# A change to a kernel

A Trainium2 kernel in raw Bass. Each change is traced through the code before it is run; then its result is given, and at the end why.

## The inputs

From the reference program:

~~~python
D_MODEL = 1024
BATCH = 1
SEQ = 512
DEPTH = 1
CHUNK = 64
Q_BLOCK = 128
HEAD_DIM = 64
N_DIFF_HEADS = 4
N_SB_HEADS = 8
DIFF_WIDTH = N_DIFF_HEADS * 2 * HEAD_DIM
SB_WIDTH = N_SB_HEADS * HEAD_DIM
MIX_WIDTH = DIFF_WIDTH + SB_WIDTH
IN_WIDTH = 3 * MIX_WIDTH
D_FF = 4 * D_MODEL
ROPE_THETA = 10000.0
NORM_EPS = 1e-6
N_MOD = 6
DEPTH_2 = 2
N_MIXERS = 2
EXPAND = 2
D_INNER = EXPAND * D_MODEL
CONV_WIDTH = 31
CONV_IN_PROJ = 3 * D_INNER
RET_HEADS = 4
RET_QK_DIM = D_MODEL // RET_HEADS
RET_V_DIM = D_INNER // RET_HEADS
RET_IN_PROJ = 2 * RET_HEADS * RET_QK_DIM + 2 * D_INNER
CHUNK_2 = 128
ROPE_BASE = 10000.0
EPS = 1e-6
N_CONV_LAYERS = (DEPTH_2 + 1) // 2
N_RET_LAYERS = DEPTH_2 // 2
_first_inputs = second_inputs
_narrow_inputs = second_inputs
M_HEADS = 8
M_DQK = 64
M_DV = 128
M_QK = M_HEADS * M_DQK
M_V = M_HEADS * M_DV
M_CONV = 4
S_HEADDIM = 64
S_INNER = D_MODEL
S_HEADS = S_INNER // S_HEADDIM
S_GROUPS = 4
S_STATE = 128
S_CONV = 4
D_FF_3 = 2752
FFN_CONV = 3
def setup_inputs(seed=0):
    out = dict(first_inputs(seed))
    for name, value in second_inputs(seed + 1).items():
        if name != "x":
            out[name + "_2"] = value
    for name, value in third_inputs(seed + 2).items():
        if name != "x":
            out[name + "_3"] = value
    return out
def setup_inputs(seed=0):
    import zlib
    import numpy as np
    out = dict(_drawn_inputs(seed))
    spreads = {}
    factors = {'mix_norm_g': 3.235, 'lambda_q1': 5.858, 'lambda_k2': 8.0, 'diff_subln_g': 4.43}
    for name, (base, spread) in spreads.items():
        noise = np.random.default_rng([zlib.crc32(name.encode()), seed]).standard_normal(out[name].shape)
        drawn = base * np.exp(spread * noise) if base else spread * noise
        out[name] = __import__('jax').numpy.asarray(drawn.astype(out[name].dtype))
    for name, factor in factors.items():
        out[name] = (out[name] * factor).astype(out[name].dtype)
    return out
~~~

## The kernel

This version passes the check below. Parts that the changes do not touch are left out, as marked.

~~~python
import math
from contextlib import ExitStack, contextmanager
import concourse.bass as bass
import numpy as np
from concourse import mybir
F32 = mybir.dt.float32
F32R = mybir.dt.float32r
I32 = mybir.dt.int32
ALU = mybir.AluOpType
ACT = mybir.ActivationFunctionType
AX_X = mybir.AxisListType.X
ds = bass.ds
P = 128
S = 512
NB = S // P
D = 1024
KC = D // P
TW = 256
# ... lines 19 to 23 left out
CONV_K = 31
# ... lines 25 to 32 left out
EXP_AND_LOG = "natural_log_exp_and_others"
# ... lines 34 to 72 left out
    for _ in range(3):
# ... lines 74 to 82 left out
def col(st, name, c, rows=P):
# ... lines 84 to 86 left out
def sems(nc, ctx, prefix, names):
# ... lines 88 to 99 left out
        self.ctx, self.programs, self.inner = ctx, {}, []
# ... lines 101 to 111 left out
    ctx = ExitStack()
    met, = sems(nc, ctx, name, "met")
    part = Part(ctx)
# ... lines 115 to 122 left out
    part.follow = follow
    return part
def zeroing(steps, passed=None):
    part = Part(ExitStack())
    done = [s for step in steps if isinstance(step, Part) for s in SEMS_OF.get(id(step.ctx), [])]
    @part.sync
    def _(sp):
        if passed:
            sp.wait_ge(*passed)
        for s in done:
            sp.sem_clear(s)
# ... lines 134 to 141 left out
    for n, part in enumerate(parts):
        before = meeting(nc, f"{name}{n}")
        for engine in ("sync", "gpsimd"):
# ... lines 145 to 152 left out
        def _(sp):
            for s in FINISHED:
                sp.sem_clear(s)
        for part in parts:
# ... lines 157 to 160 left out
    for part in parts:
        for p in [part] + part.inner:
            p.ctx.close()
    FINISHED[:] = CURRENT
    CURRENT.clear()
# ... lines 166 to 176 stand in the diff
        nonlocal r
        n = vec.shape[0]
        st.col0[name] = r
        full = n // P
        at = 0
# ... lines 182 to 214 left out
    part, beside_weights, columns, lam_part = (Part(c) for c in (ctx, *(ExitStack() for _ in range(3))))
    part.c_act = c_act
    part.first_turned = turned, 1
    @part.sync
    def _(sp):
        sp.dma_start(xt, t["x"][0].rearrange("(b p) n -> p b n", p=P)).then_inc(x_in, 16)
    @part.scalar
    def _(act):
        act.dma_start(st.small[:, 8:8 + KC], t["c"][0].rearrange("(k p) -> p k", p=P)).then_inc(c_in, 16)
        act.dma_start(st.squares[:, 0:2, :].rearrange("p s n -> p (s n)"), t["squares"][:, 0:2 * P]).then_inc(squares_in, 16)
        act.wait_ge(cleared, 1)
        for dst, src in first_moves:
            act.dma_start(dst, src).then_inc(first_rows_in, 16)
# ... lines 228 to 233 stand in the diff
    def small_loads(sp):
        sp.dma_start(st.squares[:, 2:, :].rearrange("p s n -> p (s n)"), t["squares"][:, 2 * P:]).then_inc(others_in, 16)
        for n, name in enumerate(("lambda_q1", "lambda_k1", "lambda_q2", "lambda_k2")):
            sp.dma_start(lam[:, n, :], t[name].to_broadcast([P, 64])).then_inc(lam_in, 16)
    @beside_weights.scalar
    def _(act):
        for dst, src in other_moves:
            act.dma_start(dst, src).then_inc(rows_in, 16)
        act.dma_start(st.inv_freq[:, :], t["inv_freq"]).then_inc(heads_in, 16)
        for n, (name, h) in enumerate((("m_i_bias_3", M_HEADS), ("m_f_bias_3", M_HEADS),
                                       ("s_dt_bias_3", S_HEADS), ("s_a_log_3", S_HEADS))):
            act.dma_start(st.heads[0:h, n:n + 1], t[name].rearrange("a h -> h a")).then_inc(heads_in, 16)
        act.dma_start(st.skip_row[:, :], t["s_d_3"].to_broadcast([P, S_HEADS])).then_inc(heads_in, 16)
    @lam_part.scalar
    def _(act):
        act.wait_ge(lam_done, 1)
        act.activation(st.small[:, 2:4], st.small[:, 0:2], ACT.Exp).then_inc(lam_done, 1)
    @part.gpsimd
    def _(pool):
        pool.memset(rows.rearrange("p s n -> p (s n)"), 0.0).then_inc(cleared, 1)
    @part.tensor
    def _(pe):
        pe.wait_ge(squares_in, 16)
        pe.wait_ge(x_in, 16)
        for c in range(KC):
            if c >= 4:
                pe.wait_ge(x_out, c - 3)
# ... lines 261 to 263 left out
        pe.wait_ge(first_rows_in, 16 * len(first_moves))
        pe.transpose(st.PS[:, 7, 0:P], rows[:, 0, :], st.ident).then_inc(turned, 1)
    @part.vector
    def _(dve):
        for e, c in st.eps.items():
            ins = dve.memset(c, e)
        ins.then_inc(params_out, 1)
    @columns.tensor
    def _(pe):
        pe.wait_ge(rows_in, 16 * len(other_moves))
        for s in range(1, 8):
            mm = pe.transpose(st.PS[:, 4 + (s - 1) // 4, (s - 1) % 4 * P:(s - 1) % 4 * P + used[s]],
                              rows[0:used[s], s, :], st.ident[0:used[s], 0:used[s]])
        mm.then_inc(turned, 1)
    @columns.scalar
    def _(act):
        act.wait_ge(turned, 2)
        act.activation(st.params[:, P:5 * P], st.PS[:, 4, :], ACT.Copy)
        act.activation(st.params[:, 5 * P:n_rows], st.PS[:, 5, 0:tail_rows], ACT.Copy).then_inc(params_out, 1)
    @columns.vector
    def _(dve):
        dve.wait_ge(heads_in, 16 * n_heads)
        skips = st.skip_row.rearrange("p (c h) -> p h c", h=2)
        for half in range(2):
            rows_of = slice(64 * half, 64 * half + 64)
            dve.tensor_copy(st.skip[rows_of, :], skips[rows_of, half, :])
    @lam_part.vector
    def _(dve):
        dve.wait_ge(others_in, 16)
        for k, name in enumerate(("ident", "causal_neg", "strict_neg")):
# ... lines 294 to 298 left out
        dve.tensor_reduce(st.small[:, 0:1], lam[:, 4, :], AX_X, ALU.add)
        dve.tensor_reduce(st.small[:, 1:2], lam[:, 5, :], AX_X, ALU.add).then_inc(lam_done, 1)
        dve.wait_ge(lam_done, 2)
        dve.tensor_tensor(st.small[:, 4:5], st.small[:, 3:4], st.small[:, 2:3], ALU.subtract)
# ... lines 303 to 315 stand in the diff
        nc, ctx, "ada", "asked added by_pe later_added later_summed")
    first = 2 * D // TW
# ... lines 318 to 324 stand in the diff
    part, credits, rest, later_v = (Part(c) for c in (ctx, *(ExitStack() for _ in range(3))))
    assert later % N == 0
    def load(sp, slot, s, turn, c0):
        sp.wait_ge(free[s], turn + 1)
        sp.sem_inc(asked, 1)
        sp.dma_start(slot, w[:, :, ds(c0, TW)]).then_inc(landed[s], 16)
    @part.sync
    def _(sp):
        for n in range(first):
            load(sp, SLOT(n % N), n % N, n // N, n * TW)
        sp.wait_ge(free[0], rounds + 1)
    def second_slot_free(sp):
        sp.wait_ge(free[1], rounds + 1)
    def load_later(sp, n):
        if n < 2:
            sp.wait_ge(free[2 + n], rounds + 1)
        load(sp, LATER_SLOT(n % N), n % N, n // N + rounds, (first + n) * TW)
    @credits.gpsimd
    def _(pool):
        for s in range(N):
            pool.nop().then_inc(free[s], 1)
    @part.tensor
    def _(pe):
        column = lambda n, b: st.PS[:, 6, 2 * n + b:2 * n + b + 1]
# ... lines 349 to 357 stand in the diff
            for b in range(2):
                for k in range(KC):
                    mm = pe.matmul(column(n, b), SLOT(n % N)[:, k, b * P:(b + 1) * P], silu_c[:, k:k + 1],
                                   start=(k == 0), stop=(k == KC - 1))
# ... lines 362 to 377 stand in the diff
            if k < 2:
                dve.tensor_scalar(a, tile[:, k, :], silu_c[:, k:k + 1], None, ALU.mult)
            else:
                dve.scalar_tensor_tensor(a, tile[:, k, :], silu_c[:, k:k + 1], a, ALU.mult, ALU.add)
            if k % 2 and k < KC - 1:
                dve.drain()
    @part.vector
    def _(dve):
# ... lines 386 to 394 stand in the diff
        dve.drain()
        g = st.params[:, st.col0[name]:st.col0[name] + KC]
        dve.scalar_tensor_tensor(st.gain[:, norm * KC:(norm + 1) * KC],
                                 st.mod[:, 24 * norm + 8:24 * norm + 16], 1.0, g, ALU.add, ALU.mult)
    @rest.vector
    def _(dve):
        dve.wait_ge(*first_turned)
        dve.tensor_copy(st.params[:, 0:P], st.PS[:, 7, 0:P])
        dve.wait_ge(by_pe, 1)
        dve.drain()
        bias_and_gain(dve, 0, 2 * KC, 0, "mix_norm_g")
    @later_v.vector
    def _(dve):
        dve.drain()
        with dve.Fori(0, later // N) as i:
            for s in range(N):
                dve.wait_ge(landed[s], i * 16 + 16 * (rounds + 1))
                even = later_sums[:, ds(i * N + s, 1), :]
                accumulate(dve, LATER_SLOT(s)[:, :, :], even.rearrange("p a n -> p (a n)"), odd_sum)
                dve.drain().then_inc(free[s], 1)
                dve.tensor_tensor(even.rearrange("p a n -> p (a n)"), even.rearrange("p a n -> p (a n)"), odd_sum, ALU.add)
                dve.drain().then_inc(later_added, 1)
    def sum_later(n0, n1):
        sums_of = Part(ExitStack())
        @sums_of.tensor
        def _(pe):
            pe.wait_ge(later_added, n1)
            for n in range(n0, n1):
                for b in range(2):
                    mm = pe.matmul(st.PS[:, 6, 2 * (first + n) + b:2 * (first + n) + b + 1],
                                   later_sums[:, n, b * P:(b + 1) * P], st.ones[:, 0:1], start=True, stop=True)
            mm.then_inc(later_summed, 1)
# ... lines 427 to 431 left out
    def _(dve):
        dve.wait_ge(later_summed, len(later_pe))
        bias_and_gain(dve, 2 * KC, 5 * KC, 1, "ffn_norm_g")
    part.second_slot_free = second_slot_free
    first_slot_read = free[0], rounds + 1 + later // N
    return credits, part, rest, load_later, later_v, later_pe, later_end, first_slot_read
def last_modulation_parts(nc, st, t, name, memory_free):
    ctx = ExitStack()
    N, first = D // TW, 5 * D // TW
    landed = sems(nc, ctx, name, " ".join(f"landed{n}" for n in range(N)))
    added, summed = sems(nc, ctx, name, "added summed")
    SLOT = lambda n: st.spare[:, (4 * n + 8) % 16:(4 * n + 8) % 16 + 4, :].rearrange("p c (h n) -> p (c h) n", h=2)
    sums = st.A[:, 16:18, :].rearrange("p c (h n) -> p (c h) n", h=2)
    odd = st.extra[:, 0, 0:TW]
    silu_c = st.small[:, 8:8 + KC]
    column = lambda n, b: st.PS[:, 7, 2 * (first + n) + b:2 * (first + n) + b + 1]
    w = t["ada_w"][0].rearrange("(k p) n -> p k n", p=P)
    def load(sp):
# ... lines 450 to 452 left out
    def add_up(dve, n):
# ... lines 454 to 470 left out
    part = Part(ctx)
    @part.vector
    def _(dve):
        dve.wait_ge(summed, 1)
        a, b = 5 * KC, 6 * KC
        dve.tensor_tensor(st.mod[:, a:b], st.PS[:, 7, a:b],
                          st.params[:, st.col0["ada_b"] + a:st.col0["ada_b"] + b], ALU.add)
        dve.drain()
    return part, load, add_up, sum_up
def norm_part(nc, st, name, src, width, eps, gain, shift=None, out=None, split=None, centre=False,
              silu=False, times=None, tmp=None, scratch=None, src_ready=None, banks=(4, 5), banks_free=None):
    ctx = ExitStack()
    n = len(src)
    squared, added, rstd_in, scaled = sems(nc, ctx, name, "squared added rstd scaled")
    total, centred = sems(nc, ctx, name, "total centred") if centre else [None, None]
    silued, timed = sems(nc, ctx, name, "silued timed") if silu else [None] * 2
    hi_in, lo_in = sems(nc, ctx, name, "hi lo") if split else [None, None]
    scratch = st.spare[:, 0:6, :] if scratch is None else scratch
    mean, rstd = (scratch[:, k, :] for k in (4, 5))
    NSQ = 4
    TOTAL, SUMSQ = (st.PS[:, k, :] for k in banks)
# ... lines 492 to 494 left out
    part = Part(ctx)
    part.out_ready = lambda c: (scaled, c + 1)
    part.ready = lambda k: (lo_in, k + 1)
# ... lines 498 to 510 left out
    def _(act):
# ... lines 512 to 523 left out
        act.activation(rstd, sq[:, 0, :], ACT.Exp, scale=-0.5).then_inc(rstd_in, 1)
        def hi(c):
            if times:
                act.wait_ge(timed, c + 1)
            if shift and not silu and not out:
                act.activation(split[0][c], y[c], ACT.Identity, bias=shift[c]).then_inc(hi_in, 1)
            else:
                act.activation(split[0][c], y[c], ACT.Copy).then_inc(hi_in, 1)
        LAG = 3 if silu else 0
        for c in range(n + LAG):
            if c < n and (silu or split or shift_after):
                act.wait_ge(scaled, c + 1)
                if silu:
                    act.activation(y[c], y[c], ACT.Silu, bias=shift[c]).then_inc(silued, 1)
# ... lines 538 to 543 left out
    def _(dve):
# ... lines 545 to 551 left out
        dve.wait_ge(rstd_in, 1)
        b_folded = shift and not silu and not out
        def lo(c):
            dve.wait_ge(hi_in, c + 1)
            dve.scalar_tensor_tensor(split[1][c], y[c], shift[c] if b_folded else 0.0,
                                     split[0][c].bitcast(F32), ALU.add, ALU.subtract).then_inc(lo_in, 1)
        MULT, LO = 2, (5 if times else 3)
        dve.drain()
        for c in range(n + LO):
            if c < n:
                dve.scalar_tensor_tensor(y[c], src[c], gain[c], rstd, ALU.mult, ALU.mult).then_inc(scaled, 1)
            if times and 0 <= c - MULT < n:
                dve.wait_ge(silued, c - MULT + 1)
                dve.tensor_tensor(y[c - MULT], y[c - MULT], times[c - MULT], ALU.mult).then_inc(timed, 1)
# ... lines 566 to 592 stand in the diff
            act.wait_ge(scaled, c + 1)
            act.activation(hi[c], y[c % 2], ACT.Identity, bias=shift[c]).then_inc(hi_in, 1)
    @apply.vector
    def _(dve):
        def low(c):
            dve.wait_ge(hi_in, c + 1)
            dve.scalar_tensor_tensor(lo[c], y[c % 2], shift[c], hi[c].bitcast(F32),
                                     ALU.add, ALU.subtract).then_inc(lo_in, 1)
        dve.wait_ge(rstd_in, 1)
        dve.drain()
        for c in range(KC + 2):
            if c >= 2:
                low(c - 2)
# ... lines 606 to 612 stand in the diff
        self.shift, self.inner = shift, inner
        self.ctx = ExitStack()
        (self.raw_hi, self.raw_lo, self.squared, self.added, self.total, self.rstd_in, self.made, self.hi_in,
         self.lo_in) = sems(
            nc, self.ctx, name, "raw_hi raw_lo squared added total rstd made hi lo")
        self.shift_total, self.last_total = (1, 2) if shift else (None, 1)
        self.first_made = KC + 1
        if inner:
            self.mixed, self.gained, self.rescaled = sems(nc, self.ctx, name, "mixed gained rescaled")
        A = st.A
# ... lines 623 to 625 left out
        self.acc = [A[:, scratch + k, :] for k in range(n)]
# ... lines 627 to 629 left out
        self.sums = [st.PS[:, 6 + k, :] for k in range(n)]
        self.rstd = st.PS[:, 6, :]
        self.scales = [1.0] if not inner else [None, 1.0]
        src_seg.after = self.after_tile
        self.part = Part(self.ctx)
# ... lines 635 to 644 left out
    def scalar(self, act):
        st, X = self.st, self.st.X
        def squares(c):
            act.wait_ge(*self.src.result_ready(c))
            if not self.inner and 3 <= c < 6:
                act.wait_ge(self.added, c - 2)
            if self.inner and 2 <= c < 6:
                act.wait_ge(self.added, c - 1)
# ... lines 653 to 674 left out
        act.activation(self.rstd, self.acc[0], ACT.Exp, scale=-0.5).then_inc(self.rstd_in, 1)
# ... lines 676 to 702 left out
    def vector(self, dve):
        st, X = self.st, self.st.X
# ... lines 705 to 746 left out
        st = self.st
# ... lines 748 to 763 left out
class CentredNorm:
    EARLY, HALF = 6, 2
    def __init__(self, nc, st, name, src_seg, eps, gain, bias, split=None, pre=None, scratch=None):
        self.st, self.src, self.gain, self.bias, self.split, self.pre = st, src_seg, gain, bias, split, pre
        self.eps = eps * pre[1] if pre else eps
        self.ctx = ExitStack()
# ... lines 770 to 777 left out
        scratch = st.spare if scratch is None else scratch
        spare = lambda k: scratch[:, k, :]
        bank = lambda k: st.PS[:, k, :]
# ... lines 781 to 783 left out
        self.TOTAL, self.SUMSQ, self.REST = bank(4), bank(5), bank(7)
# ... lines 785 to 787 left out
        self.rstd = bank(7) if split else spare(11)
        src_seg.after = self.after_tile
        src_seg.within = self.within_tile
        self.sums_at, self.squares_at, self.squares_within = (5, None, 0) if pre else (3, 7, 3)
        self.at = (0, 0) if pre else (0, 1)
        self.part = Part(self.ctx)
# ... lines 794 to 802 left out
    def after_tile(self, dve, i, p):
        X = self.st.X
# ... lines 805 to 830 left out
        pe.matmul(self.SUMSQ, self.st.ones, self.sq[c], start=(c == 0 and not self.pre),
                  stop=(c == KC - 1)).then_inc(self.summed, 1)
    def tensor(self, pe):
        X, ones = self.st.X, self.st.ones
# ... lines 835 to 851 left out
    def scalar(self, act):
        st, X = self.st, self.st.X
# ... lines 854 to 869 left out
        act.activation(self.pivot, self.TOTAL, ACT.Copy, scale=1.0 / (self.EARLY * P)).then_inc(self.pivot_in, 1)
# ... lines 871 to 884 left out
        act.activation(self.rstd, self.sq[0], ACT.Exp, scale=-0.5).then_inc(self.rstd_in, 1)
# ... lines 886 to 896 left out
    def second_half(self, pool):
        X = self.st.X
# ... lines 899 to 902 left out
    def vector(self, dve):
        X = self.st.X
# ... lines 905 to 938 left out
def split_part(nc, st, name, src, hi, lo):
    ctx = ExitStack()
    made, hi_in, lo_in = sems(nc, ctx, name, "made hi lo")
    part = Part(ctx)
    part.ready = lambda k: (lo_in, k + 1)
    @part.scalar
    def _(act):
        act.wait_ge(made, 1)
        for c in range(len(src)):
            act.activation(hi[c], src[c], ACT.Copy).then_inc(hi_in, 1)
    @part.vector
    def _(dve):
        dve.drain().then_inc(made, 1)
        for c in range(len(src)):
            dve.wait_ge(hi_in, c + 1)
            dve.tensor_tensor(lo[c], src[c], hi[c].bitcast(F32), ALU.subtract).then_inc(lo_in, 1)
# ... lines 955 to 958 left out
        self.halves = halves
# ... lines 960 to 986 left out
        at = [q for q, ph in enumerate(self.phases) if ph.dve]
        return i * len(at) + (self.post0 + at.index(p) + 1)
    def staged_at(self, i, p):
        at = [q for q, ph in enumerate(self.phases) if ph.stages]
        return i * len(at) + (self.stage0 + at.index(p) + 1)
    def made_at(self, i, p):
        at = [q for q, ph in enumerate(self.phases) if ph.halves]
# ... lines 994 to 1004 left out
def tiles(w, rhs, n, col0, act=None, dve=None, **more):
    order, halves = more.pop("order", None), more.pop("halves", None)
# ... lines 1007 to 1033 left out
def keep_busy(pe, st, bank, n):
    for _ in range(n):
        pe.matmul(bank[:, 0:P], st.ones, st.ident, start=True, stop=True)
def weights_sems(nc, name):
    ctx = ExitStack()
    return ctx, sems(nc, ctx, name, "landed0 landed1 acc_free0 acc_free1 split_done multiplied staged posted "
                                    "taken asked made rounded pair_split bank_done")
def weights_part(st, ctx, weight_sems, steps):
# ... lines 1042 to 1066 left out
        before = sum((g.base + q) % 2 == slot for q in range(p))
# ... lines 1068 to 1078 left out
    def among_products(pe, g, j, ks):
# ... lines 1080 to 1086 left out
        hi, lo = g.rhs
# ... lines 1088 to 1101 left out
        ins = ph.act(act, acc_of(slot if g.own_banks else 0), i, p)
# ... lines 1103 to 1114 left out
    part = Part(ctx)
    part.inner = [g for g in steps if isinstance(g, Part)]
# ... lines 1117 to 1143 left out
    def _(dve):
        def seg(g):
# ... lines 1146 to 1150 left out
            for t, turn, slot, i, p in seg_tiles(dve, g):
# ... lines 1152 to 1163 left out
                if ph.halves:
                    ins.then_inc(made, 1)
                    hi, lo = (h[:, ds(i * 4 + (2 * p + g.chunk0), 2), :] for h in ph.halves)
# ... lines 1167 to 1177 left out
    def _(pool):
        pool.nop().then_inc(split_done, SLOTS)
        pool.nop().then_inc(multiplied, SLOTS)
        def seg(g):
            full, rem = divmod(g.rows, P)
            parts = [(P, slice(0, full))] + ([(rem, slice(full, full + 1))] if rem else [])
            for t, turn, slot, i, p in seg_tiles(pool, g, peel=g.beside is not None):
# ... lines 1185 to 1187 left out
                cols = g.width_of(p)
# ... lines 1189 to 1207 left out
    def _(pe):
# ... lines 1209 to 1226 left out
        def seg(g):
# ... lines 1228 to 1233 left out
            for t, turn, slot, i, p in seg_tiles(pe, g):
# ... lines 1235 to 1239 left out
                hi, lo = g.rhs
# ... lines 1241 to 1243 left out
                cols = g.width_of(p)
# ... lines 1245 to 1337 left out
def to_chunks(st, c0, func=ACT.Copy, scale=1.0, step=4):
# ... lines 1339 to 1353 left out
def add_to_x(st, gate=None, x_scale=1.0):
# ... lines 1355 to 1366 left out
def rope_parts(nc, st, t, tables_free, groups=((0, 4, 1), (5, 2, 6), (3, 7))):
    ctx = ExitStack()
# ... lines 1369 to 1376 left out
    def _(sp):
        sp.wait_ge(*tables_free)
        sp.dma_start(st.spare[:, 0:2, :], t["rope"]).then_inc(tables_in, 16)
    def group(chunks_of):
        part = Part(ExitStack())
        @part.tensor
        def _(pe):
            for c in chunks_of:
                n = ORDER.index(c)
                if BANK[n] in BANK[:n]:
                    pe.wait_ge(by_sin, max(k for k in range(n) if BANK[k] == BANK[n]) + 1)
                pe.matmul(ROTATED(c), st.sq["rot"], st.A[:, c, :], start=True, stop=True).then_inc(rotated, 1)
# ... lines 1389 to 1402 left out
    ctx = ExitStack()
    (scored, maxed, exped, weighted, turned, wt_copied, summed, squared, ss_in, rstd_in, head_out) = sems(
        nc, ctx, "diff", "scored maxed exped weighted turned wt_copied summed squared ss rstd head_out")
    z_in, logged, sp_in, joined, suffixed, a_in, pv_done, pair_out, opened, hi_in, lo_in = sems(
        nc, ctx, "stick", "z logged softplus joined suffixed a pv pair_out opened hi lo")
    later_of, first_of = (lambda h: 2 * h + 1), (lambda h: 2 * h + 2)
    DH, SH, scale = DIFF_W // P, 8, 64 ** -0.5
# ... lines 1410 to 1413 left out
    cols = lambda n: st.cols[:, 16 * (n % 2):16 * (n % 2) + 16]
# ... lines 1415 to 1427 left out
    part = Part(ctx)
    part.ready = lambda k: (lo_in, SPLIT.index(k) + 1)
    part.all_split = lo_in, KC
    part.k_order = SPLIT
    part.first_head_done = head_out, 1
# ... lines 1433 to 1697 left out
    def _(pool):
        for h in range(SH - 1):
            pool.wait_ge(sp_in, later_of(h))
            if h:
                pool.wait_ge(suffixed, first_of(h - 1))
            pool.tensor_tensor(JOINED, area(SP, 1, 2), area(SP, 2), ALU.add)
            pool.drain()
            pool.tensor_tensor(JOINED[:, P:2 * P], JOINED[:, P:2 * P], area(SP, 3), ALU.add).then_inc(joined, 1)
    return part
def rotary_parts(nc, st, t, memory_free, chunk_ready):
    ctx = ExitStack()
# ... lines 1709 to 1714 left out
    def _(sp):
        sp.wait_ge(*memory_free)
        sp.dma_start(posi, t["positions_2"].to_broadcast([P, S])).then_inc(pos_in, 16)
    @sines.scalar
    def _(act):
        act.wait_ge(angled, 1)
        act.activation(sin, ang, ACT.Sin)
        act.activation(half_sin, ang, ACT.Sin, scale=0.5).then_inc(sine, 1)
# ... lines 1723 to 1732 left out
        for part in TWO_PI:
# ... lines 1734 to 1758 left out
    ctx = ExitStack()
    decay_in, scored, decayed, pv_done, copied, squared, added, ss_in, rstd_in, normed = sems(
        nc, ctx, "ret", "decay scored decayed pv copied squared added ss rstd normed")
# ... lines 1762 to 1766 left out
    part, release, loading = Part(ctx), Part(ExitStack()), Part(ExitStack())
    @loading.sync
    def _(sp):
        sp.wait_ge(*rotated)
        sp.dma_start(st.spare[:, 0:4, :], t["decay"]).then_inc(decay_in, 16)
# ... lines 1772 to 1855 left out
    def _(pe):
        pe.wait_ge(decayed, NB * RET_HEADS)
        pe.wait_ge(copied, NB * RET_HEADS)
    @release.scalar
    def _(act):
        act.wait_ge(normed, NB * RET_HEADS)
# ... lines 1862 to 1871 left out
    ctx = ExitStack()
# ... lines 1873 to 1875 left out
    part, rest = Part(ctx), Part(ExitStack())
# ... lines 1877 to 1907 left out
    def _(act):
        act.preload_act_table_set(EXP_AND_LOG)
        act.wait_ge(biased, 1)
        act.activation(t1, g_f, ACT.Abs)
        act.drain()
        act.activation(t1, t1, ACT.Exp, scale=-1.0)
        act.drain()
        act.activation(t1, t1, ACT.Ln, bias=1.0).then_inc(logged, 1)
        act.wait_ge(m_ready, 1)
        act.activation(floor, t2, ACT.Exp, scale=-1.0).then_inc(floor_in, 1)
    @rest.tensor
    def _(pe):
        pe.wait_ge(scanned, 1)
        pe.wait_ge(floor_in, 1)
        for n, rows in enumerate((g_i, floor)):
            for b in range(NB):
                at = (n * NB + b) * M_HEADS
                mm = pe.transpose(st.PS[:, 6, at:at + M_HEADS], rows[:, b * P:(b + 1) * P], st.ident[hs, hs])
        mm.then_inc(turned, 1)
    return part, rest
def mlstm_part(nc, st, beside, next_beside):
    ctx = ExitStack()
    (scored, spread, exped, weighted, pv_done, kept, squared, measured, rstd_in, scaled, turned, head_out) = sems(
        nc, ctx, "ml", "scored spread exped weighted pv kept squared measured rstd scaled turned head_out")
# ... lines 1932 to 1937 left out
    SS, T, LN, R, FLOOR = (table(k) for k in range(5))
    at = lambda b: slice(b * P, S)
# ... lines 1940 to 1944 left out
    part = Part(ctx)
# ... lines 1946 to 2104 left out
    ctx = ExitStack()
    biased, logged, rate_in, dt_in, summed, ended, decayed, turned, free, cols_in = sems(
        nc, ctx, "steps", "biased logged rate dt summed ended decayed turned free cols")
# ... lines 2108 to 2110 left out
    part, rest = Part(ctx), Part(ExitStack())
# ... lines 2112 to 2139 left out
    def _(dve):
        dve.wait_ge(turned, 1)
        dve.tensor_scalar(st.cols[:, 0:64], st.PS[:, 6, 0:64], -1.0, None, ALU.mult)
        dve.tensor_copy(st.cols[:, 64:128], st.PS[:, 6, 64:128])
        dve.tensor_copy(st.spare[:, 9, 64:192], st.PS[:, 6, 128:256])
        dve.drain().then_inc(cols_in, 1)
# ... lines 2146 to 2153 left out
        act.activation(t1, t1, ACT.Exp, scale=-1.0)
        act.drain()
        act.activation(t1, t1, ACT.Ln, bias=1.0).then_inc(logged, 1)
# ... lines 2157 to 2162 left out
    def _(pe):
        pe.wait_ge(dt_in, 1)
        pe.wait_ge(summed, 1)
        pe.wait_ge(decayed, 1)
        for n, rows in enumerate((total, dt, grown, left)):
            for b in range(NB):
                mm = pe.transpose(st.PS[:, 6, 64 * n + 16 * b:64 * n + 16 * b + 16], rows[:, b * P:(b + 1) * P],
                                  st.ident[hs, hs])
        mm.then_inc(turned, 1)
    return part, rest
def mamba_inputs_part(nc, st, name, first, x_ready, banks_free):
    ctx = ExitStack()
    turned, scaled = sems(nc, ctx, name, "turned scaled")
    XT = st.A[:, 0:8, :].rearrange("p (b c) n -> p b (c n)", b=NB)
    dt = st.cols[:, 64:128].rearrange("p (b h) -> p b h", b=NB)
    part = Part(ctx)
    part.done = (scaled, 4)
    @part.tensor
    def _(pe):
        pe.wait_ge(*banks_free)
        for c in range(first, first + 4):
            pe.wait_ge(*x_ready(c))
            for b in range(NB):
                mm = pe.transpose(st.PS[:, 4 + c % 4, b * P:(b + 1) * P], st.A[:, 16 + c, b * P:(b + 1) * P], st.ident)
            mm.then_inc(turned, 1)
    @part.vector
    def _(dve):
        for c in range(first, first + 4):
            dve.wait_ge(turned, c - first + 1)
            dve.tensor_tensor(XT[:, :, c * P:(c + 1) * P].rearrange("p b (r n) -> p b r n", r=2),
                              st.PS[:, 4 + c % 4, :].rearrange("p (b r n) -> p b r n", b=NB, r=2),
                              dt[:, :, 2 * c:2 * c + 2].unsqueeze(3).to_broadcast([P, NB, 2, 64]),
                              ALU.mult).then_inc(scaled, 1)
    return part
def mamba_parts(nc, st, b_ready, c_ready, x_done, beside):
    ctx = ExitStack()
# ... lines 2199 to 2214 left out
    sums = lambda h: st.PS[:, (6, 7, 4, 5)[h] if h < 4 else 2 + h % 2, :]
# ... lines 2216 to 2219 left out
    turn, front, kept_early, last_input, part = (Part(c) for c in (*(ExitStack() for _ in range(4)), ctx))
# ... lines 2221 to 2238 left out
    def _(pe):
        pe.wait_ge(*x_done)
        for g in range(S_GROUPS):
            pe.wait_ge(*b_ready(g))
        for b in range(NC):
            for g in range(S_GROUPS):
                mm = pe.transpose(st.PS[:, 4 + b, g * P:(g + 1) * P], st.A[:, 24 + g, b * P:(b + 1) * P], st.ident)
            mm.then_inc(bt_in, 1)
        pe.matmul(st.PS[:, 7, 0:64], st.ident[:, P - 1:P].to_broadcast([P, P]), st.spare[:, 9, 64:128],
                  start=True, stop=True).then_inc(end_in, 1)
    @turn.scalar
    def _(act):
        for b in range(NC):
            act.wait_ge(bt_in, b + 1)
            act.activation(BT[b], st.PS[:, 4 + b, :], ACT.Copy).then_inc(bt_kept, 1)
        act.wait_ge(end_in, 1)
        act.activation(st.spare[:, 9, 192:256], st.PS[:, 7, 0:64], ACT.Copy).then_inc(dec_in, 1)
# ... lines 2256 to 2259 left out
    def _(pool):
        pool.wait_ge(*x_done)
        for b in range(NC - 1):
            decayed_input(pool, b)
    @last_input.gpsimd
    def _(pool):
        pool.wait_ge(s_in, 1)
        decayed_input(pool, NC - 1)
    @kept_early.scalar
    def _(act):
        act.wait_ge(s_in, 1)
        act.activation(STATE[0], S_NEW, ACT.Copy).then_inc(state_in, 1)
        for g in range(2):
            act.wait_ge(cb_in, g + 1)
            act.activation(st.A[:, 24 + g, :], scores(g), ACT.Copy).then_inc(kept, 1)
# ... lines 2275 to 2416 left out
def group_norm_parts(nc, st, src, gain, hi, lo, src_ready):
    ctx = ExitStack()
    squared, ss_in, rstd_in, scaled, hi_in, done = sems(nc, ctx, "gn", "squared ss rstd scaled hi done")
    SQ = lambda c: st.spare[:, 8 + c, :]
    squares, part = Part(ctx), Part(ExitStack())
    part.ready = lambda k: (done, k + 1)
    @squares.scalar
    def _(act):
        for c in range(8):
            act.wait_ge(*src_ready(c))
            act.activation(SQ(c), src[c], ACT.Square).then_inc(squared, 1)
    @part.tensor
    def _(pe):
        pe.wait_ge(squared, 8)
        for g in range(S_GROUPS):
            pe.matmul(st.PS[:, 4 + g, :], st.ones, SQ(2 * g), start=True, stop=False)
            pe.matmul(st.PS[:, 4 + g, :], st.ones, SQ(2 * g + 1), start=False, stop=True).then_inc(ss_in, 1)
    @part.scalar
    def _(act):
        act.preload_act_table_set(EXP_AND_LOG)
        for g in range(S_GROUPS):
            act.wait_ge(ss_in, g + 1)
            act.activation(SQ(2 * g), st.PS[:, 4 + g, :], ACT.Ln, bias=st.eps_col(1e-6), scale=1.0 / (2 * P))
            act.drain()
            act.activation(SQ(2 * g), SQ(2 * g), ACT.Exp, scale=-0.5).then_inc(rstd_in, 1)
        for c in range(8):
            act.wait_ge(scaled, c + 1)
            act.activation(hi[c], src[c], ACT.Copy).then_inc(hi_in, 1)
# ... lines 2445 to 2456 left out
class LastNorm:
    def __init__(self, nc, st, t, out, seg, eps, gain, gain_row, bias_row, rows_free):
        self.st, self.t, self.out, self.seg, self.eps, self.gain = st, t, out, seg, eps, gain
# ... lines 2460 to 2491 left out
    def x_in(self, c):
# ... lines 2493 to 2547 left out
    def add(self, dve, acc, c):
        X = self.st.X[:, c, :]
# ... lines 2550 to 2665 left out
def conv_module_steps(nc, st, w, rhs, rescale):
# ... lines 2667 to 2672 left out
    sums = st.PS[:, 4:8, :]
# ... lines 2674 to 2677 left out
    BESIDE = len(PROD)
    LAST = 3
    DIAGONAL = range(BESIDE + 1, BESIDE + 9, 2)
    diagonal = lambda b, n: st.spare[:, 7 + b, n * P:(n + 1) * P]
# ... lines 2682 to 2693 left out
    def act_products(e, i, p, posted, begins=2):
        e.wait_ge(half_in, i * 2 + (p // 3 + 1))
        for n in range(begins):
            for b in range(2):
# ... lines 2698 to 2700 left out
                e.activation(sums[:, 2 * (k % 2) + b, :], U[:, b, k:k + S], ACT.Identity,
                             bias=param(st, "conv_dw_b_2", i * 4 + (2 * (p // 3) + b)) if n == 0 else 0.0,
# ... lines 2703 to 2767 left out
    def conv_last(e, i, p):
# ... lines 2769 to 2771 left out
        even, odd = ([k for k in range(BESIDE + 2, CONV_K) if k % 2 == n and k not in DIAGONAL] for n in range(2))
# ... lines 2773 to 2807 left out
def conv_norm_parts(nc, st, name, src, eps, gain, shift, times, split, conv_in):
# ... lines 2809 to 2818 left out
    TOTAL, SUMSQ, REST = st.PS[:, 0, :], st.PS[:, 1, :], st.PS[:, 2, :]
    pivot, logs = st.spare[:, 7, :], st.spare[:, 12, :]
    pivot_v, offset, rstd, square_mean = (st.PS[:, k, :] for k in range(3, 7))
# ... lines 2822 to 2854 left out
    def _(act):
# ... lines 2856 to 2875 left out
        def hi(c):
# ... lines 2877 to 3042 left out
def program(nc, t, out):
# ... lines 3044 to 3049 left out
    with ctx:
# ... lines 3051 to 3081 left out
        st.eps = {1e-6: misc[:, 2:3], 1e-5: misc[:, 3:4], 1e-5 * 1e-6: misc[:, 4:5]}
        st.eps_col = lambda e: st.eps[e]
        st.sq = {n: st.squares[:, k, :] for k, n in enumerate(CONST_SQ)}
        st.ident, st.ones = st.sq["ident"], st.sq["ones"]
# ... lines 3086 to 3088 left out
        X = chunks(st.X, 0, KC)
        H, B = (st.Hh, st.Hl), (st.Bh, st.Bl)
        halves = lambda pair: (chunks(pair[0], 0, KC), chunks(pair[1], 0, KC))
        both = (chunks(st.Hh, 0, 8) + chunks(st.Bh, 0, 8), chunks(st.Hl, 0, 8) + chunks(st.Bl, 0, 8))
        pcols = lambda name, n, first=0: [col(st, name, first + c) for c in range(n)]
        mcols = lambda k: [st.mod[:, 8 * k + c:8 * k + c + 1] for c in range(KC)]
        gcols = lambda k: [st.gain[:, 8 * k + c:8 * k + c + 1] for c in range(KC)]
# ... lines 3096 to 3105 stand in the diff
            dv = wide_tiles(w_in, H, 1, 1024, to_tokens(tokens(8, 4)))
            sq = tiles(w_in, H, 2, 1536, act=to_chunks(st, 12, scale=0.125))
            sk = tiles(w_in, H, 2, 2048, act=to_chunks(st, 16))
            sv = wide_tiles(w_in, H, 1, 2560, to_tokens(tokens(20, 4)))
# ... lines 3110 to 3112 left out
            dq.beside_load = lambda sp, i, p: mod_products.second_slot_free(sp) if p == 0 else [small_loads(sp), *(load_later(sp, n) for n in beside[1])]
            dq.by_pairs = True
            dq.kept_busy = 8
            rope_tables, rope, rope_done = rope_parts(nc, st, t, slot_read)
# ... lines 3117 to 3123 stand in the diff
            part = Part(ExitStack())
            @part.vector
            def _(dve):
                vector_halves(st, dve, st.mod[:, 24:32])
                a, b = (st.col0[name] for name in ("final_norm_g", "conv_norm_2"))
                dve.tensor_tensor(st.gain_3_4[:, 0:KC], st.params[:, a:a + KC], st.params[:, b:b + KC], ALU.mult)
                dve.tensor_scalar(st.gain_3_4[:, KC:2 * KC], st.params[:, a:a + KC], D ** -0.5, None, ALU.mult)
# ... lines 3131 to 3133 left out
        def second_steps(attention, done):
            w_out = tiles(t["w_out"][0], H, 4, 0, dve=add_to_x(st, st.mod[:, 16:24]), ready=attention.ready)
            w_out.k_order = attention.k_order
            norm2 = EarlyNorm(nc, st, "n2", w_out, 1e-6, gcols(1), halves(H), shift=mcols(3))
# ... lines 3138 to 3161 left out
            def rescale(pool):
                pool.wait_ge(norm4.rstd_in, 3)
                for c in range(KC):
                    pool.wait_ge(norm4.gained, c + 1)
                    pool.tensor_tensor(st.X[:, c, :], st.X[:, c, :], rstd3, ALU.mult).then_inc(norm4.rescaled, 1)
# ... lines 3167 to 3206 left out
        def third_steps():
# ... lines 3208 to 3212 left out
            def to_parts(e, acc, i, p):
# ... lines 3214 to 3216 left out
                hi = st.Bh[:, ds(i * 4 + 2 * p, 2), :]
# ... lines 3218 to 3273 left out
                def _(act):
                    for j, x in enumerate(waiting):
                        act.activation(st.A[:, 2 * j:2 * j + 2, :], x, ACT.Sigmoid)
                    act.drain()
# ... lines 3278 to 3309 left out
                def _(act):
                    for b in range(2):
                        act.activation(held_z[b], held_z[b], ACT.Silu).then_inc(activated, 1)
                @part.vector
                def _(dve):
                    for b in range(2):
                        dve.wait_ge(activated, b + 1)
                        y = st.A[:, 16 + b, :]
                        dve.tensor_tensor(y, y, held_z[b], ALU.mult).then_inc(times, 1)
# ... lines 3319 to 3359 left out
~~~

## The check

Each version is built for the chip and then run in the instruction-level simulator with its race detector on. The run must end, and the outputs must be finite and agree with the reference within bounds. A version can fail by a data race, a semaphore race, a deadlock, NaN or inf, wrong values, a read of memory that it has not written, or a refusal by the build. The simulator fills memory that was never written with NaN and refuses most reads of bytes that still belong to an earlier tile.

## Change 1, to the kernel above

~~~diff
--- before.py
+++ after.py
@@ -166,11 +166,12 @@
 def load_parts(nc, st, t):
     ctx = ExitStack()
     (cleared, lam_in, heads_in, rows_in, x_in, turned, params_out, xt_turned, x_out,
-     lam_done, c_in, c_act, squares_in, first_rows_in, others_in) = sems(
+     lam_done, c_in, c_act, squares_in, first_rows_in, others_in, rstd_in) = sems(
         nc, ctx, "ld", "cleared lam_in heads_in rows_in x_in turned params_out xt_turned x_out lam_done c_in c_act "
-                 "squares_in first_rows_in others_in")
+                 "squares_in first_rows_in others_in rstd")
     rows = st.A[:, 22:24, :].rearrange("p c (s n) -> p (c s) n", s=4)
     xt = st.A[:, 2:10, :].rearrange("p (b c) n -> p b (c n)", b=NB)
+    squares_of, logs, rstd = (st.cols[:, n * NB:(n + 1) * NB] for n in range(3))
     lam = st.extra[:, 1, :].rearrange("p (v n) -> p v n", n=64)
     moves, r, st.col0 = [], 0, {}
     def place(name, vec):
@@ -228,6 +229,16 @@
         silu_c = st.small[:, 8:8 + KC]
         act.wait_ge(c_in, 16)
         act.activation(silu_c, silu_c, ACT.Silu).then_inc(c_act, 1)
+        act.wait_ge(x_in, 16)
+        for b in range(NB):
+            act.activation(st.A[:, 10 + 2 * b:12 + 2 * b, :].rearrange("p c n -> p (c n)"), xt[:, b, :], ACT.Square,
+                           accum_out=squares_of[:, b:b + 1])
+        act.preload_act_table_set(EXP_AND_LOG)
+        act.drain()
+        act.wait_ge(params_out, 1)
+        act.activation(logs, squares_of, ACT.Ln, bias=st.eps_col(1e-6), scale=1.0 / D)
+        act.drain()
+        act.activation(rstd, logs, ACT.Exp, scale=-0.5).then_inc(rstd_in, 1)
         for c in range(KC):
             act.wait_ge(xt_turned, c + 1)
             act.activation(st.X[:, c, :], st.PS[:, c % 4, :], ACT.Copy).then_inc(x_out, 1)
@@ -303,13 +314,14 @@
         dve.drain()
         dve.tensor_scalar(st.neg_lam, st.small[:, 4:5], -LAMBDA_INIT, None, ALU.add)
         dve.tensor_scalar(st.subln, col(st, "diff_subln_g", 0), 1.0 - LAMBDA_INIT, None, ALU.mult)
-    part.eps_in = params_out, 1
+    part.rstd, part.rstd_in = rstd, (rstd_in, 1)
+    part.ident_in = squares_in, 16
     return part, small_loads, beside_weights, columns, lam_part
-def modulation_parts(nc, st, t, c_act, first_turned, norm_sum):
+def modulation_parts(nc, st, t, c_act, first_turned, rstd_rows, diagonals):
     ctx = ExitStack()
     SLOT = lambda s: st.raw_slot(s) if s < 2 else LATER_SLOT(s - 2)
     LATER_SLOT = lambda s: st.spare[:, 4 * s:4 * s + 4, :].rearrange("p c (h n) -> p (c h) n", h=2)
-    N, BY_PE = 4, (2, 5)
+    N, BY_PE, WARM = 4, (2, 5), 6
     landed = sems(nc, ctx, "ada", " ".join(f"landed{s}" for s in range(N)))
     free = sems(nc, ctx, "ada", " ".join(f"free{s}" for s in range(N)))
     asked, added, by_pe, later_added, later_summed = sems(
@@ -318,7 +330,8 @@
     later = 5 * D // TW - first
     rounds, by_dve = first // N, [n for n in range(first) if n not in BY_PE]
     silu_c = st.small[:, 8:8 + KC]
-    sums = st.A[:, 24:24 + len(by_dve), :].rearrange("p c (h n) -> p (c h) n", h=2)
+    sums = st.A[:, 24:24 + len(by_dve) // 2, :].rearrange("p c (h n) -> p (c h) n", h=2)
+    odds = st.A[:, 27:27 + len(by_dve) // 2, :].rearrange("p c (h n) -> p (c h) n", h=2)
     later_sums = st.A[:, 24:32, :].rearrange("p c (h n) -> p (c h) n", h=2)
     odd_sum = st.extra[:, 0, 0:TW]
     w = t["ada_w"][0].rearrange("(k p) n -> p k n", p=P)
@@ -349,9 +362,8 @@
         def add_up(k):
             pe.wait_ge(added, k + 1)
             for b in range(2):
-                for odd in range(2):
-                    mm = pe.matmul(column(by_dve[k], b), sums[:, 2 * k + odd, b * P:(b + 1) * P],
-                                   st.ones[:, 0:1], start=(odd == 0), stop=(odd == 1))
+                mm = pe.matmul(column(by_dve[k], b), sums[:, k, b * P:(b + 1) * P], st.ones[:, 0:1],
+                               start=True, stop=True)
             return mm
         def whole(n):
             pe.wait_ge(landed[n % N], 16 * (n // N) + 16)
@@ -362,16 +374,14 @@
             mm.then_inc(free[n % N], 1)
         pe.wait_ge(c_act, 1)
         whole(BY_PE[0])
-        for c in range(KC // 2):
-            norm_sum(pe, c)
-        add_up(0)
-        for c in range(KC // 2, KC):
-            norm_sum(pe, c)
-        add_up(1)
+        rstd_rows(pe)
+        for k in range(3):
+            add_up(k)
         whole(BY_PE[1])
-        for k in range(2, len(by_dve)):
-            mm = add_up(k)
-        mm.then_inc(by_pe, 1)
+        for k in range(3, len(by_dve) - 1):
+            add_up(k)
+        keep_busy(pe, st, st.PS[:, 0, :], WARM)
+        add_up(len(by_dve) - 1).then_inc(by_pe, 1)
     def accumulate(dve, tile, even, odd):
         for k in range(KC):
             a = odd if k % 2 else even
@@ -386,9 +396,11 @@
         dve.wait_ge(c_act, 1)
         for k, n in enumerate(by_dve):
             dve.wait_ge(landed[n % N], 16 * (n // N) + 16)
-            accumulate(dve, SLOT(n % N), sums[:, 2 * k, :], sums[:, 2 * k + 1, :])
-            dve.drain().then_inc(added, 1)
-            dve.sem_inc(free[n % N], 1)
+            accumulate(dve, SLOT(n % N), sums[:, k, :], odds[:, k, :])
+            dve.drain().then_inc(free[n % N], 1)
+            dve.tensor_tensor(sums[:, k, :], sums[:, k, :], odds[:, k, :], ALU.add).then_inc(added, 1)
+            if k == 1:
+                diagonals(dve)
     def bias_and_gain(dve, a, b, norm, name):
         dve.tensor_tensor(st.mod[:, a:b], st.PS[:, 6, a:b],
                           st.params[:, st.col0["ada_b"] + a:st.col0["ada_b"] + b], ALU.add)
@@ -566,27 +578,24 @@
             if split and c >= LO:
                 lo(c - LO)
     return part
-def first_norm_parts(nc, st, src, eps, gain, shift, hi, lo, scratch, eps_in):
+def first_norm_parts(nc, st, src, load, gain, shift, hi, lo, scratch):
     ctx = ExitStack()
-    squared, added, rstd_in, scaled, hi_in, lo_in = sems(nc, ctx, "n1", "squared added rstd scaled hi lo")
-    sums, apply = Part(ctx), Part(ExitStack())
-    SUMSQ, rstd = st.PS[:, 5, :], st.PS[:, 5, :]
+    diagonal, rstd_in, scaled, hi_in, lo_in = sems(nc, ctx, "n1", "diagonal rstd scaled hi lo")
+    apply = Part(ctx)
+    rstd = st.PS[:, 5, :]
     y = [st.PS[:, 4, :], st.PS[:, 7, :]]
-    def norm_sum(pe, c):
-        pe.wait_ge(squared, c + 1)
-        pe.matmul(SUMSQ, st.ones, scratch[:, c % 4, :], start=(c == 0), stop=(c == KC - 1)).then_inc(added, 1)
-    @sums.scalar
-    def _(act):
-        act.drain()
-        for c in range(KC):
-            if c >= 4:
-                act.wait_ge(added, c - 3)
-            act.activation(scratch[:, c % 4, :], src[c], ACT.Square).then_inc(squared, 1)
-        act.wait_ge(added, KC)
-        act.wait_ge(*eps_in)
-        act.activation(scratch[:, 0, :], SUMSQ, ACT.Ln, bias=st.eps_col(eps), scale=1.0 / D)
-        act.drain()
-        act.activation(rstd, scratch[:, 0, :], ACT.Exp, scale=-0.5).then_inc(rstd_in, 1)
+    at = lambda b: scratch[:, b * P:(b + 1) * P]
+    def diagonals(dve):
+        dve.wait_ge(*load.ident_in)
+        dve.wait_ge(*load.rstd_in)
+        for b in range(NB):
+            ins = dve.tensor_scalar(at(b), st.ident, load.rstd[:, b:b + 1], None, ALU.mult)
+        ins.then_inc(diagonal, 1)
+    def rstd_rows(pe):
+        pe.wait_ge(diagonal, 1)
+        for b in range(NB):
+            mm = pe.matmul(rstd[:, b * P:(b + 1) * P], st.ones, at(b), start=True, stop=True)
+        mm.then_inc(rstd_in, 1)
     @apply.scalar
     def _(act):
         for c in range(KC):
@@ -606,7 +615,7 @@
                 dve.drain()
             if c < KC:
                 dve.scalar_tensor_tensor(y[c % 2], src[c], gain[c], rstd, ALU.mult, ALU.mult).then_inc(scaled, 1)
-    return sums, apply, norm_sum, lambda k: (lo_in, k + 1)
+    return apply, diagonals, rstd_rows, lambda k: (lo_in, k + 1)
 class EarlyNorm:
     def __init__(self, nc, st, name, src_seg, eps, gain, split, shift=None, inner=None, scratch=19):
         self.nc, self.st, self.src, self.eps, self.gain, self.split = nc, st, src_seg, eps, gain, split
@@ -3096,10 +3105,10 @@
         tokens = lambda a, n: st.A[:, a:a + n, :].rearrange("p (b c) n -> p b (c n)", b=NB)
         def first_steps():
             load, small_loads, beside_weights, columns, lam_part = load_parts(nc, st, t)
-            norm_sums, norm1, norm_sum, norm1_ready = first_norm_parts(
-                nc, st, X, 1e-6, gcols(0), mcols(0), *halves(H), st.A[:, 16:22, :], load.eps_in)
+            norm1, diagonals, rstd_rows, norm1_ready = first_norm_parts(
+                nc, st, X, load, gcols(0), mcols(0), *halves(H), st.A[:, 18, :])
             slots_free, mod_products, mod_rest, load_later, mod_later, mod_sums, mod_end, slot_read = modulation_parts(
-                nc, st, t, load.c_act, load.first_turned, norm_sum)
+                nc, st, t, load.c_act, load.first_turned, rstd_rows, diagonals)
             w_in = t["w_in"][0]
             dq = tiles(w_in, H, 2, 0, act=to_chunks(st, 0), ready=norm1_ready)
             dk = tiles(w_in, H, 2, 512, act=to_chunks(st, 4))
@@ -3117,7 +3126,7 @@
             sv.amid_wide = {(0, 3): rope[1].programs.pop("tensor"), (1, 0): mod_sums[3].programs.pop("tensor"),
                             (1, 1): rope[2].programs.pop("tensor")}
             attention = attention_part(nc, st, rope_done, *halves(H))
-            return (slots_free, load, norm_sums, mod_products, mod_rest), [
+            return (slots_free, load, mod_products, mod_rest), [
                 norm1, lam_part, mod_later, dq, beside_weights, dk, dv, mod_sums[0], columns, sq, mod_sums[1], sk, rope_tables, mod_sums[2], rope[0], sv,
                 rope[1], rope[2], mod_end, attention]
         def shift_columns():
~~~

### Trace

1. The hunks, in order.
 - `load_parts`: new semaphore `rstd_in`; new views `squares_of, logs, rstd` = `st.cols` columns 0-3, 4-7 and 8-11.
 - Load's ACT program: four Squares into A 10-17 with `accum_out`, then a table preload, Ln and Exp, all placed before the eight copies PSUM banks 0-3 -> X.
 - The end of `load_parts`: `eps_in` goes; `rstd`, `rstd_in` and `ident_in` are exported.
 - `modulation_parts`: arguments changed, `WARM = 6`; `sums` shrinks to A 24-26, `odds` takes A 27-29.
 - PE `add_up`: one matmul per column instead of two. The PE order changes: `norm_sum` calls go, `rstd_rows` and `keep_busy(pe, st, st.PS[:, 0, :], WARM)` come in.
 - DVE product loop: `free` rides on the drain, a `tensor_tensor` joins even and odd and increments `added`; `diagonals` runs after k = 1.
 - `first_norm_parts`: the `sums` part (ACT squares, Ln, Exp) goes; `diagonals` writes A 18, `rstd_rows` writes bank 5.
 - `first_steps`: wiring, and `norm_sums` drops out of the tuple.

2. Shapes of the modulation sums. `first` = 2048/256 = 8, `by_dve` = [0,1,3,4,6,7], six entries. `sums` is 3 chunks of 512 = 6 rows of 256, and `odds` is likewise 6 rows in A 27-29. Trip k = 0 writes row 0 of each, drains, adds row 0 to row 0 and increments `added` to 1. Trip k = 5 uses row 5, the last. `add_up(k)` waits `added` k+1 and reads row k. No row is reused, and `later_v` overwrites A 24 onwards only after `rest` has waited `by_pe`, which the last `add_up` increments. This place holds.

3. Is a raw slot freed too early? `dve.drain().then_inc(free[n % N], 1)` comes after the last `accumulate` instruction, and the new add reads only `sums` and `odds`. The count per turn is still one. Closed.

4. Statistics. `xt[p, b, n]` is token 128b+p, so the accumulated Square gives one sum per token in `squares_of[:, b]`. `act.drain()` stands before Ln and again before Exp. The bias column `st.eps_col(1e-6)` is memset by DVE, and `act.wait_ge(params_out, 1)` covers it; the second increment of `params_out` lies later on ACT itself. Scale 1/D and exponent -0.5 give the right rstd. DVE reads it after `dve.wait_ge(*load.rstd_in)`.

5. Spreading. `at(b)` = ident * rstd[:, b], 128 columns each, filling A 18. With `st.ones` stationary, out[m, j] is the sum over p of ident[p, j] * rstd[p, b], that is rstd of token 128b+j, in bank 5 columns 128b to 128b+127. Each matmul is a complete group in its own columns, so a `first_mm` clearing bits in that bank loses nothing. `ins.then_inc(diagonal, 1)` sits on the last of four in-order DVE writes. The values are right.

6. Could the engines block each other? ACT needs Pool's `cleared`, x, the DVE memsets and c; none of these needs PE. DVE reaches `diagonals` after n = 0 and 1, whose loads need only the Pool credits. PE's transposes c = 4 to 7 wait `x_out` 1 to 4, which ACT gives after its Exp. No cycle appears.

7. The removed block carried waits. The old `norm_sum` had `pe.wait_ge(squared, c + 1)`, and `squared` came from an ACT program placed after all eight X copies; the old `rstd_in` also came from ACT after those copies. Who now orders the readers of X? `apply.vector` waits the new PE-side `rstd_in`. PE has passed `x_out` 4 in its transposes (c = 7 waits c - 3 = 4), so X[0] to X[3] are covered. For X[4], the loop at c = 4 first calls `low(2)`, which waits `hi_in` 3; that increment comes from the apply ACT program, queued after the copies. The same covers X[5] to X[7]. This suspicion closes.

8. The other side of the same removal is the PSUM banks the copies read. ACT copies chunk c from bank c % 4, so chunk 4 is read from bank 0 and raises `x_out` to 5. PE's highest wait in the load part is `x_out` 4, met by the copy of chunk 3. Now `keep_busy` runs `pe.matmul(bank[:, 0:P], st.ones, st.ident, ...)` six times into bank 0, columns 0-127, which chunk 4's copy reads. What orders these writes after that copy?

9. Every PE wait between the transposes and `keep_busy`:
 - `first_rows_in`, raised by DMAs that ACT issues at the start.
 - `c_act`, raised by ACT before Square.
 - `landed[2]` and `landed[1]`, raised by DMAs gated by `free`, which Pool, PE and DVE raise.
 - `diagonal`, raised by DVE, which waited load's `rstd_in`; ACT raises that before the first copy.
 - `added` 1 to 5, raised by DVE after `c_act`, `landed` and load's `rstd_in`.

 None lies after chunk 4's copy on ACT. Lines 261 to 263, inside the transpose loop, are left out; they hold the transposes and the `xt_turned` increment that ACT waits on, and the printed wait for that loop is the `x_out` one. In time the copy is likely to finish before the loads of n = 6 arrive, but the ordering rests on timing alone.

10. The consequence. The Trainium skill's PSUM page says two engines on one bank and quadrant at the same time collide, and nothing in hardware arbitrates. Here a TensorE write and a ScalarE read of the same bytes have no semaphore path between them. Before the change, `norm_sum` of chunk 0 already waited behind all the copies, and PE wrote no bank 0 to 3 in this stretch.

11. Remaining places. Bank 5's next writers are the column transposes, in a part after `norm1`, as with the old rstd. Squares in A 10-17 miss `xt` (2-9), `rows` (22-23) and A 18. DVE's `st.ident` read is behind `squares_in` 16, the same wait PE uses for it.

12. Weighing. Arithmetic, counts and progress hold, and the X reads are covered by `x_out` 4 and `hi_in`. The one fault found is `keep_busy` on bank 0 against the copy of chunk 4, unordered on every schedule. A detector that works by ordering should report it; one that needs a real overlap in time might let it through. The forecast is a data race.

Verdict before the run: it fails with a data race (chance of passing: 22 in 100).

### Result

The version failed with a data race.

~~~text
PsumBankConflict: PSUM bank conflict (core 0): PE WRITE(PS) and the earlier Activation READ(PS) both use PSUM bank 0, partitions 0-31, and nothing orders them: the earlier instruction is Activation instruction #23 and engine PE is only synchronized with Activation instructions through #22.
Prior Instruction I-142 : ACT Activation wait:S[ld_xt_turned]>=5 out=[dt.float32@X_set+2048:[[4096, 128], [1, 512]]] in=[dt.float32@PS_set:[[4096, 128], [1, 512]], 0, 1, 0] func=ActivationFunctionType.Copy  update:S[ld_x_out]++1
Current Instruction I-241 :  PE Matmult out=[dt.float32@PS_set:[[4096, 128], [1, 128]]] in=[dt.float32@squares_set:[[1152, 128], [1, 128]], dt.float32@squares_set+128:[[1152, 128], [1, 128]]] start_tensor_calc=True stop_tensor_calc=True tile_size=(128, 128) tile_position=(0, 0) 
~~~

## Trying a fix

Steps 8 and 9 found this fault. I-241 is a `keep_busy` matmul into bank 0; I-142, Activation #23, is chunk 4's copy (`ld_xt_turned` >= 5), while PE knows ACT only through #22, chunk 3's copy. PE must wait for `x_out`; waiting for all eight also frees banks 1-3.

~~~diff
--- before.py
+++ after.py
@@ -317,6 +317,7 @@
     part.rstd, part.rstd_in = rstd, (rstd_in, 1)
     part.ident_in = squares_in, 16
+    part.x_kept = x_out, KC
     return part, small_loads, beside_weights, columns, lam_part
-def modulation_parts(nc, st, t, c_act, first_turned, rstd_rows, diagonals):
+def modulation_parts(nc, st, t, c_act, first_turned, rstd_rows, diagonals, x_kept):
     ctx = ExitStack()
     SLOT = lambda s: st.raw_slot(s) if s < 2 else LATER_SLOT(s - 2)
@@ -381,4 +382,5 @@
         for k in range(3, len(by_dve) - 1):
             add_up(k)
+        pe.wait_ge(*x_kept)
         keep_busy(pe, st, st.PS[:, 0, :], WARM)
         add_up(len(by_dve) - 1).then_inc(by_pe, 1)
@@ -3109,5 +3111,5 @@
                 nc, st, X, load, gcols(0), mcols(0), *halves(H), st.A[:, 18, :])
             slots_free, mod_products, mod_rest, load_later, mod_later, mod_sums, mod_end, slot_read = modulation_parts(
-                nc, st, t, load.c_act, load.first_turned, rstd_rows, diagonals)
+                nc, st, t, load.c_act, load.first_turned, rstd_rows, diagonals, load.x_kept)
             w_in = t["w_in"][0]
             dq = tiles(w_in, H, 2, 0, act=to_chunks(st, 0), ready=norm1_ready)
~~~

Eight copies raise `x_out` to 8, so the wait orders the warm matmuls, and every later PE write to banks 0-3, after their reads. It cannot block: ACT needs only the eight transposes, which PE has already issued, and its rstd work, which waits on no later PE instruction. The same ACT queue raises all counts, so no semaphore race arises. The remaining risk is a second conflict hidden behind this one, in lines left out. Chance of passing: 88 in 100.

The patched version passed the check.

The run confirms that `pe.wait_ge(*x_kept)` cures the race and that nothing blocks; it was not run on a chip. Count 5 already covers bank 0. Given up is any overlap of the warm matmuls with ACT's last copies.

## Why change 1 failed

The deciding rule is the Trainium skill's PSUM page: two engines must not use one bank and quadrant at once. Before the change, `norm_sum` held PE behind `squared`, which ACT raised after its last copy. On a chip an overlap would raise the collision error, and the colliding copy would mostly read wrong data. Whether one occurs there was not tried: the copies probably finish long before `added` reaches 5.

The trace in hindsight. The forecast was right, and by the true cause; steps 8 and 9 decided it.

Step 9 is false in "`added` 1 to 5, raised by DVE after `c_act`, `landed` and load's `rstd_in`": `diagonals` runs after k = 1 has raised `added` to 2, so only 3 to 5 follow load's `rstd_in`. The conclusion stands, since none follows the copies.

Step 11's "Bank 5's next writers are the column transposes" rests on left-out lines of `weights_part`. The result settles step 12's doubt: the check needs only missing order. No second fault showed when the patched version ran.

To carry over. When a block that carried an engine's waits is removed, or an access to PSUM is added, look up every earlier access by another engine to the same bank and quadrant, and find the wait, direct or through a third engine, that orders the new access after it.
